# A change to a kernel

A Trainium2 kernel in Tile. Each change is traced through the code before it is run; then its result is given, and at the end why.

## The reference

~~~python
import numpy as np
def setup_inputs():
    batch, m, k, n = 16, 512, 1024, 768
    return {
        "x": np.random.randn(batch, m, k).astype(np.float32),
        "weight": np.random.randn(k, n).astype(np.float32),
        "sub_value": np.random.randn(batch, m, n).astype(np.float32),
    }
def reference(x: np.ndarray, weight: np.ndarray, sub_value: np.ndarray) -> np.ndarray:
    return (np.matmul(x, weight) - sub_value).astype(np.float32)
import numpy as _np_drawn
_drawn = setup_inputs
def setup_inputs():
    _np_drawn.random.seed(147538502)
    return _drawn()
~~~

## The kernel

This version passes the check below.

~~~python
from contextlib import ExitStack
import concourse.bass as bass
import concourse.tile as tile
from concourse import bass_utils, mybir
from concourse._compat import with_exitstack
from concourse.ordered_engine_set import OrderedEngineSet
P = 128
Q = 32
F32 = mybir.dt.float32
F16 = mybir.dt.float16
SEGMENTS = [(at, 8) for at in range(0, 64, 8)]
NX, NSO = 16, 32
N16, NXT, NPT, NPO = 4, 4, 2, 3
N16P, NXTP = 2, 1
TA = 2
CA = 2
LEAD_DVE = 7
LEAD_TURN = 5
EARLY = 4
PER = 6
HEAD = 3
ON_DVE = frozenset(range(10, 60, 6))
HEAD_SLOT = None
LOOP = (4, 6, 10)
TRANSFERS = [
    ('x', 0, 1), ('w', 0, 1), ('x', 1, 1), ('w', 1, 1), ('x', 2, 1), ('w', 2, 1),
    ('x', 3, 2), ('w', 3, 1), ('s', 0, 1), ('x', 5, 3), ('s', 1, 3), ('x', 8, 4),
    ('s', 4, 4), ('x', 12, 4), ('s', 8, 8), ('x', 16, 2), ('x', 18, 6), ('s', 16, 8),
    ('x', 24, 8), ('o', 0, 8), ('s', 24, 8), ('x', 32, 8), ('s', 32, 8), ('x', 40, 8),
    ('o', 8, 8), ('o', 16, 8), ('s', 40, 8), ('x', 48, 8), ('s', 48, 8), ('x', 56, 7), ('p', 63, 1),
    ('o', 24, 8), ('o', 32, 8), ('s', 56, 8), ('o', 40, 8), ('o', 48, 8), ('o', 56, 5),
    ('o', 61, 2), ('o', 63, 1),
]
PARTS = (121, 126), (0, 121), (126, 128)
class Queue:
    def __init__(self, nc, engine):
        self.nc, self.engine, self.ops, self.seen = nc, engine, [], {}
    def add(self, make, waits=(), then=None, always=False):
        need = []
        for sem, value in waits:
            if value > 0 and (always or self.seen.get(sem.name, 0) < value):
                self.seen[sem.name] = value
                need.append((sem, value))
        self.ops.append((make, need, then))
    def emit(self, ops, value=lambda sem, v: v, after=lambda sem: None):
        for make, need, then in ops:
            for sem, v in need[:-1]:
                self.engine.wait_ge(sem, value(sem, v))
                after(sem)
            ins = make()
            if need:
                sem, v = need[-1]
                ins.wait_op(sem, value(sem, v), "sem-ge")
                after(sem)
            if then:
                ins.then_inc(*then)
    def emit_loop(self, bodies):
        first, second = bodies[0], bodies[1]
        sems, firsts, steps = {}, {}, {}
        for one in bodies:
            assert [[s.name for s, _ in n] for _, n, _ in one] == [[s.name for s, _ in n] for _, n, _ in first]
        for make, need, then in first:
            for sem, v in need:
                sems[sem.name] = sem
                firsts.setdefault(sem.name, []).append(v)
        later = {}
        for make, need, then in second:
            for sem, v in need:
                later.setdefault(sem.name, []).append(v)
        grow = {s: later[s][0] - firsts[s][0] for s in firsts}
        for n, one in enumerate(bodies):
            at = {s: iter(v) for s, v in firsts.items()}
            for _, need, _ in one:
                for sem, v in need:
                    assert v == next(at[sem.name]) + n * grow[sem.name]
        for s, v in firsts.items():
            steps[s] = [b - a for a, b in zip(v, v[1:] + [v[0] + grow[s]])]
        regs = {s: self.engine.alloc_register(f"at_{s}") for s in sems}
        for s, r in regs.items():
            self.engine.reg_mov(r, firsts[s][0])
        left = {s: iter(v) for s, v in steps.items()}
        def after(sem):
            step = next(left[sem.name])
            if step:
                self.engine.reg_add(regs[sem.name], regs[sem.name], step)
        with self.nc.Fori(0, len(bodies), engines=OrderedEngineSet([self.engine.engine]), head_slot=HEAD_SLOT):
            self.emit(first, value=lambda sem, v: regs[sem.name], after=after)
@with_exitstack
def kernel_body(
    ctx: ExitStack,
    tc: tile.TileContext,
    x: bass.AP,
    weight: bass.AP,
    sub_value: bass.AP,
    out: bass.AP,
):
    nc = tc.nc
    x_flat = x.flatten_outer_dims()
    sub_flat = sub_value.flatten_outer_dims()
    out_flat = out.flatten_outer_dims()
    M_TOT, K = x_flat.shape
    _, N = weight.shape
    n_mt = M_TOT // P
    NS = N // 2
    KW = K // 2
    n_c = KW // P
    def view(flat, at, n):
        first, size = next(one for one in SEGMENTS if one[0] <= at < sum(one))
        assert at + n <= first + size
        rows = flat[first * P : (first + size) * P].rearrange("(p j) c -> p j c", p=P, j=size)
        return rows[:, at - first : at - first + n]
    w_c = weight.rearrange("(c p r) n -> c p r n", p=P, r=2)
    section = ctx.enter_context(ExitStack())
    section.enter_context(tc.tile_critical(no_gpsimd_drain=True))
    def sbuf(name, shape, dtype):
        return ctx.enter_context(nc.sbuf_tensor(name, shape, dtype)).ap()
    def psum(name, shape, dtype):
        return ctx.enter_context(nc.psum_tensor(name, shape, dtype)).ap()
    ident = sbuf("ident", [P, P], F32)
    ones = sbuf("ones", [P, Q], F32)
    along = sbuf("along", [P, Q], F32)
    across = sbuf("across", [P, Q], F32)
    w_sb = sbuf("w_sb", [P, n_c, 2, N], F16)
    x_ring = sbuf("x_ring", [P, NX, K], F32)
    so_ring = sbuf("so_ring", [P, NSO, N], F32)
    x16_b = sbuf("x16_b", [P, N16, K], F16)
    xt_b = sbuf("xt_b", [P, NXT, K], F16)
    x16p_b = sbuf("x16p_b", [P, N16P, 2, K], F16)
    xtp_b = sbuf("xtp_b", [P, NXTP, 2, K], F16)
    idle_w = sbuf("idle_w", [P, P], F16)
    stub = sbuf("stub", [P, 2], F16)
    mark = sbuf("mark", [P, 1], F32)
    idle_x = sbuf("idle_x", [P, 512], F16)
    pt_b = psum("pt_b", [P, NPT, K], F16)
    po_b = psum("po_b", [P, NPO, 2, 512], F32)
    counter = {}
    for name in ("ident", "idle", "w", "cast", "evac", "pair", "turn", "mul", "finish"):
        counter[name] = tc.alloc_semaphore(name)
    so_far = dict.fromkeys(counter, 0)
    def count(name):
        so_far[name] += 1
        return (counter[name], 1)
    sp, pe = Queue(nc, nc.sync), Queue(nc, nc.tensor)
    act, dve, pool = Queue(nc, nc.scalar), Queue(nc, nc.vector), Queue(nc, nc.gpsimd)
    pool.add(lambda: nc.gpsimd.memset(idle_w, 0.0), then=count("idle"))
    pool.add(lambda: nc.gpsimd.memset(idle_x, 0.0), then=count("idle"))
    dve.add(lambda: nc.vector.memset(ones, 1.0), then=count("ident"))
    dve.add(lambda: nc.vector.memset(ident, 0.0), then=count("ident"))
    dve.add(lambda: nc.vector.tensor_tensor_scan(
        out=along, data0=ones, data1=ones, initial=0.0, op0=mybir.AluOpType.mult, op1=mybir.AluOpType.add,
    ), waits=[(counter["ident"], 1)], then=count("ident"))
    dve.add(lambda: nc.vector.transpose(across, along), waits=[(counter["ident"], 3)], then=count("ident"))
    for a in range(P // Q):
        here = slice(a * Q, (a + 1) * Q)
        dve.add(lambda here=here: nc.vector.tensor_tensor(
            out=ident[here, here], in0=along[here], in1=across[here], op=mybir.AluOpType.is_equal,
        ), waits=[(counter["ident"], 4)], then=count("ident"))
    made = so_far["ident"]
    ready = (counter["pair"], counter["evac"])
    def loaded_matmul(out, weights, moving, start, stop):
        with nc.discard():
            full = nc.tensor.matmul(out, weights, moving, start=start, stop=stop).ins
        return nc.tensor.add_instruction(mybir.InstMatmult(
            name=nc.get_next_instruction_name(), engine=full.engine, ins=list(full.ins), outs=list(full.outs),
            start_tensor_calc=full.start_tensor_calc, stop_tensor_calc=full.stop_tensor_calc,
            tile_size=full.tile_size, tile_position=full.tile_position, ldweights=False,
        ))
    landed = {}
    cast_at, evac_at, pair_at, turn_at, mul_at, finish_at, w_at = {}, {}, {}, {}, {}, {}, {}
    slot = {}
    used = dict.fromkeys(("x16", "xt", "x16p", "xtp", "pt", "po"), 0)
    holder = {}
    def take(pool_name, n, mi):
        b = used[pool_name] % n
        used[pool_name] += 1
        slot[pool_name, mi] = b
        before = holder.get((pool_name, b))
        holder[pool_name, b] = mi
        return b, before
    todo = list(TRANSFERS)
    done = {"w": set(), "x": set(), "s": set(), "o": set(), "cast": set(), "finish": set()}
    staged = {}
    lanes = []
    of_x, of_s, of_o = {}, {}, {}
    known = set()
    def lane(tag):
        for one in lanes:
            if one["tags"] <= known:
                break
        else:
            one = {"sem": tc.alloc_semaphore(f"lane{len(lanes)}"), "value": 0, "tags": set()}
            lanes.append(one)
        one["value"] += 16
        one["tags"].add(tag)
        return one["sem"], one["value"]
    def issue():
        nonlocal known
        while todo:
            kind, at, n = todo[0]
            span = set(range(at, at + n))
            old = {t - NX if kind == "x" else t - NSO for t in span}
            need, by = {
                "w": (set(), "o"),
                "x": ({t for t in old if t >= 0}, "cast"),
                "p": ({at - NX}, "cast"),
                "s": ({t for t in old if t >= 0}, "o"),
                "o": (span, "finish"),
            }[kind]
            if not need <= done[by]:
                return
            todo.pop(0)
            done["x" if kind == "p" else kind] |= span
            if kind == "p":
                here, there = x_ring[:, at % NX], view(x_flat, at, 1)[:, 0]
                waits, landed["x", at] = [(counter["cast"], cast_at[at - NX]), *landed["x", at - 1]], []
                for low, high in PARTS:
                    sem = tc.alloc_semaphore(f"part{low}")
                    pool.add(lambda low=low, high=high, here=here, there=there: nc.gpsimd.dma_start(
                        out=here[low:high], in_=there[low:high], max_dma_last_dim=2048,
                    ), waits, (sem, 16))
                    landed["x", at].append((sem, 16))
                continue
            if kind == "w":
                first = NSO - 2 * (n_c - at)
                st = so_ring[:, first : first + 2]
                sem, value = lane((kind, at))
                sp.add(lambda st=st, at=at: nc.sync.dma_start(out=st, in_=w_c[at]), then=(sem, 16))
                for r in range(2):
                    dve.add(
                        lambda at=at, r=r, st=st: nc.vector.tensor_copy(out=w_sb[:, at, r], in_=st[:, r]),
                        waits=[(sem, value)], then=count("w"),
                    )
                    staged[first + r] = so_far["w"]
                w_at[at] = so_far["w"]
                continue
            ring, size, flat = {
                "x": (x_ring, NX, x_flat), "s": (so_ring, NSO, sub_flat), "o": (so_ring, NSO, out_flat)
            }[kind]
            here = ring[:, at % size : at % size + n]
            there = view(flat, at, n)
            waits = []
            if kind == "x" and need:
                waits.append((counter["cast"], max(cast_at[t] for t in need)))
                last = max(need, key=lambda t: cast_at[t])
                known |= {tag for t, tag in of_x.items() if t in cast_at and cast_at[t] <= cast_at[last]}
            if kind == "s":
                for t in need:
                    waits += landed["o", t]
                    known.add(of_o[t])
                for t in span:
                    if t % NSO in staged:
                        waits.append((counter["w"], staged.pop(t % NSO)))
                        known |= {("w", c) for c in w_at if w_at[c] <= waits[-1][1]}
            if kind == "o":
                waits.append((counter["finish"], max(finish_at[t] for t in need)))
                known |= {of_s[t] for t in finish_at if finish_at[t] <= max(finish_at[u] for u in need)}
            sem, value = lane((kind, at))
            for t in span:
                landed[kind, t] = [(sem, value)]
                {"x": of_x, "s": of_s, "o": of_o}[kind][t] = (kind, at)
            if kind == "o":
                here, there = there, here
            sp.add(lambda here=here, there=there: nc.sync.dma_start(out=here, in_=there), waits, (sem, 16))
    def cast(mi):
        assert mi in done["x"]
        done["cast"].add(mi)
        x_in = x_ring[:, mi % NX]
        first = mi - mi % 2
        waits = list(landed["x", mi])
        if first in ON_DVE:
            if mi == first:
                b, before = take("x16p", N16P, mi)
                if before is not None:
                    waits.append((counter["pair"], pair_at[before]))
            to = x16p_b[:, slot["x16p", first], mi - first]
        else:
            b, before = take("x16", N16, mi)
            if before is not None:
                waits.append((counter["turn"], turn_at[before]))
            to = x16_b[:, b]
        act.add(lambda: nc.scalar.copy(out=to, in_=x_in), waits, count("cast"))
        cast_at[mi] = so_far["cast"]
        issue()
    def transposes(mi):
        def one(c):
            def f():
                waits = []
                if c == 0:
                    b, before = take("pt", NPT, mi)
                    waits.append((counter["cast"], cast_at[mi]))
                    if before is not None:
                        waits.append((counter["evac"], evac_at[before]))
                b = slot["pt", mi]
                words = pt_b[:, b].bitcast(F32)[:, c * P : (c + 1) * P]
                from_ = x16_b[:, slot["x16", mi]].bitcast(F32)[:, c * P : (c + 1) * P]
                last = c == n_c - 1
                pe.add(lambda: nc.tensor.transpose(words, from_, ident), waits, count("turn") if last else None)
                if last:
                    turn_at[mi] = so_far["turn"]
                    waits = [(counter["turn"], turn_at[mi])]
                    if mi - mi % 2 == EARLY:
                        if mi == EARLY:
                            take("xtp", NXTP, mi)
                        to = xtp_b[:, slot["xtp", EARLY], mi - EARLY]
                    else:
                        d, before = take("xt", NXT, mi)
                        if before is not None:
                            waits.append((counter["mul"], mul_at[before]))
                        to = xt_b[:, d]
                    act.add(lambda: nc.scalar.copy(out=to, in_=pt_b[:, b]), waits, count("evac"))
                    evac_at[mi] = so_far["evac"]
            return f
        return [one(c) for c in range(n_c)]
    def transposes_dve(mi):
        x16 = x16p_b[:, slot["x16p", mi]].bitcast(F32).rearrange("p j (c q) -> p (j c) q", c=n_c)
        blocks = [(a, b) for a in range(P // Q) for b in range(P // Q)]
        def one(n, a, b):
            def f():
                waits = []
                if n == 0:
                    d, before = take("xtp", NXTP, mi)
                    waits.append((counter["cast"], cast_at[mi + 1]))
                    if before is not None:
                        waits.append((counter["mul"], mul_at[before + 1]))
                xt = xtp_b[:, slot["xtp", mi]].bitcast(F32).rearrange("p j (c m) -> p (j c) m", c=n_c)
                last = n == len(blocks) - 1
                dve.add(lambda: nc.vector.transpose(
                    xt[b * Q : (b + 1) * Q, :, a * Q : (a + 1) * Q],
                    x16[a * Q : (a + 1) * Q, :, b * Q : (b + 1) * Q],
                ), waits, count("pair") if last else None)
                if last:
                    pair_at[mi] = so_far["pair"]
            return f
        return [one(n, a, b) for n, (a, b) in enumerate(blocks)]
    def matmuls(mi, c):
        first = mi - mi % 2
        on_dve = first in ON_DVE or first == EARLY
        waits = []
        if c == 0:
            b, before = take("po", NPO, mi)
            if on_dve:
                waits.append((counter["pair"], pair_at[first]))
            if not on_dve:
                waits.append((counter["evac"], evac_at[mi]))
            elif mi == first:
                waits.append((counter["evac"], evac_at[mi + 1 if mi == EARLY else mi - 1]))
            if before is not None:
                waits.append((counter["finish"], finish_at[before]))
        if mi < HEAD:
            waits.append((counter["w"], w_at[c]))
        xt = xtp_b[:, slot["xtp", first], mi - first] if on_dve else xt_b[:, slot["xt", mi]]
        po = po_b[:, slot["po", mi]]
        for r in range(2):
            weights = xt[:, 2 * P * c + r : 2 * P * (c + 1) : 2]
            pe.add(lambda weights=weights: nc.tensor.ldweights(weights, tile_position=(0, 0)), [w for w in waits if w[0] in ready])
            waits = [w for w in waits if w[0] not in ready]
            for h in range(2):
                last = c == n_c - 1 and r == 1 and h == 1
                pe.add(lambda r=r, h=h, weights=weights: loaded_matmul(
                    po[:, h, :NS],
                    weights,
                    w_sb[:, c, r, h * NS : (h + 1) * NS],
                    start=(c == 0 and r == 0),
                    stop=(c == n_c - 1 and r == 1),
                ), waits, count("mul") if last else None)
                waits = []
        if c == n_c - 1:
            mul_at[mi] = so_far["mul"]
    def finish(mi):
        assert mi in done["s"]
        done["finish"].add(mi)
        o = so_ring[:, mi % NSO].rearrange("p (h n) -> p h n", h=2)
        po = po_b[:, slot["po", mi]]
        dve.add(lambda: nc.vector.tensor_tensor(
            out=o, in0=po[:, :, :NS], in1=o, op=mybir.AluOpType.subtract
        ), [*landed["s", mi], (counter["mul"], mul_at[mi])], count("finish"))
        finish_at[mi] = so_far["finish"]
        issue()
    issue()
    def idle(n):
        pe.add(lambda: nc.tensor.ldweights(idle_w, tile_position=(0, 0)), [(counter["idle"], 2)])
        for _ in range(n):
            pe.add(lambda: loaded_matmul(po_b[:, NPO - 1, 0], idle_w, idle_x, start=True, stop=True))
    def lead(mi):
        return LEAD_DVE if mi - mi % 2 in ON_DVE else TA + CA
    def transpose_tile(mi):
        for f in transposes(mi):
            f()
    idle(13)
    cast(0)
    pe.add(lambda: loaded_matmul(po_b[:, NPO - 1, 0], idle_w, idle_x, start=True, stop=True), [(counter["ident"], made)])
    transpose_tile(0)
    idle(5)
    matmuls(0, 0)
    cast(1)
    transpose_tile(1)
    idle(4)
    matmuls(0, 1)
    matmuls(1, 0)
    matmuls(1, 1)
    cast(2)
    transpose_tile(2)
    idle(3)
    matmuls(0, 2)
    matmuls(1, 2)
    for c in range(3):
        matmuls(2, c)
    cast(3)
    transpose_tile(3)
    for mi in range(HEAD):
        matmuls(mi, 3)
        finish(mi)
    cast(HEAD + 1)
    transpose_tile(HEAD + 1)
    ahead = HEAD + TA
    if EARLY is not None:
        cast(HEAD + 2)
        tr = transposes(HEAD + 2)
        for c in range(n_c):
            matmuls(HEAD, c)
            for f in tr[2 * c : 2 * c + 2] if c < 2 else []:
                f()
        finish(HEAD)
        ahead += 1
    if EARLY is not None:
        pool.add(lambda: nc.gpsimd.memset(mark, 0.0), [(counter["evac"], evac_at[EARLY + 1])], count("pair"))
        pair_at[EARLY] = so_far["pair"]
    for mi in range(ahead, n_mt):
        if mi - lead(mi) <= HEAD:
            cast(mi)
    waiting = []
    marks = {}
    for mi in range(HEAD + (EARLY is not None), n_mt):
        marks[mi] = len(pe.ops)
        if LOOP and mi >= LOOP[0] and (mi - LOOP[0]) % LOOP[1] == 0 and mi <= LOOP[0] + LOOP[1] * LOOP[2]:
            pe.seen.clear()
        t = mi + TA
        tr = transposes(t) if ahead <= t < n_mt and t - t % 2 not in ON_DVE else []
        for c in range(n_c):
            matmuls(mi, c)
            if tr:
                tr[c]()
        for t in range(max(mi, ahead), n_mt + 2 * (EARLY is not None)):
            if t - (lead(t) if t < n_mt else LEAD_DVE) == mi:
                cast(t) if t < n_mt else act.add(
                    lambda t=t: nc.scalar.copy(out=stub[:, t - n_mt : t - n_mt + 1], in_=ident[:, :1]), [(counter["ident"], made)], count("cast")
                )
        finish(mi)
        if mi + LEAD_TURN in ON_DVE:
            waiting += transposes_dve(mi + LEAD_TURN)
        for f in waiting[:PER]:
            f()
        del waiting[:PER]
    assert not todo
    marks[n_mt] = len(pe.ops)
    for q in (sp, pool, act, dve):
        q.emit(q.ops)
    first, size, times = LOOP
    pe.emit(pe.ops[: marks[first]])
    ends = [marks[first + size * n] for n in range(times + 1)]
    pe.emit_loop([pe.ops[a:b] for a, b in zip(ends, ends[1:])])
    pe.emit(pe.ops[ends[-1] :])
    left = [one for one in lanes if not one["tags"] <= known]
    last = next(one for one in left if of_o[n_mt - 1] in one["tags"])
    for one in left:
        if one is not last:
            nc.sync.wait_ge(one["sem"], one["value"])
    section.close()
    with tc.tile_critical(sync_engine=mybir.EngineType.SP, no_gpsimd_drain=True):
        nc.sync.wait_ge(last["sem"], last["value"])
_INS = ['x', 'weight', 'sub_value']
_OUTS = [((16, 512, 768), 'float32')]
def kernel(**inputs):
    import numpy as _np
    import concourse.bacc as _bacc
    import concourse.tile as _tile
    from concourse import mybir as _mybir
    from concourse.bass_utils import run_bass_kernel_spmd as _run
    nc = _bacc.Bacc("TRN2", target_bir_lowering=False, num_devices=1)
    arrays, args = {}, []
    for name in _INS:
        a = _np.ascontiguousarray(inputs[name])
        if a.dtype.kind in "iu":
            a = a.astype(_np.int64)
        arrays[f"in_{name}_dram"] = a
        args.append(nc.dram_tensor(f"in_{name}_dram", a.shape, _mybir.dt.from_np(a.dtype), kind="ExternalInput").ap())
    for i, (shape, dtype) in enumerate(_OUTS):
        dt = _mybir.dt.from_np(_np.dtype(dtype))
        args.append(nc.dram_tensor(f"out_{i}_dram", shape, dt, kind="ExternalOutput").ap())
    with _tile.TileContext(nc) as tc:
        kernel_body(tc, *args)
    r = _run(nc, [arrays], core_ids=[0])
    got = tuple(r.results[0][f"out_{i}_dram"] for i in range(len(_OUTS)))
    return got[0]
~~~

## The check

Each version is built for the chip and then run in the instruction-level simulator with its race detector on. The run must end, and the outputs must be finite and agree with the reference within bounds. A version can fail by a data race, a semaphore race, a deadlock, NaN or inf, wrong values, a read of memory that it has not written, or a refusal by the build. The simulator fills memory that was never written with NaN and refuses most reads of bytes that still belong to an earlier tile. Tile gives a tile its slot at its first write; tiles of one tag take their slots in the order in which the code first writes them, while other ready work may be reordered; a deadlock over slots is found when the kernel is built. The race detector takes semaphore waits and drains, with what follows from them, as order. Queue order serves between TensorE's matmuls and transposes, except in the row-tile case below; on another engine it does not order a compute instruction's write after an earlier compute instruction's read, whatever the distance. It also counts as data races, when nothing orders them, two engines on one PSUM bank and 32-partition quadrant, reads included; two matmuls from different row tiles of one tiling mode into one bank and quadrant; and two Pool instructions in which different Q7 cores both read or both write the same 16 partitions, the cores being counted from each operand's start partition. A wait on an engine's compute instruction covers its earlier compute instructions. Most reads of SBUF or PSUM bytes last written under another tensor's name are refused, padding included.

## Change 1, to the kernel above

~~~diff
--- before.py
+++ after.py
@@ -27,11 +27,12 @@
     ('x', 3, 2), ('w', 3, 1), ('s', 0, 1), ('x', 5, 3), ('s', 1, 3), ('x', 8, 4),
     ('s', 4, 4), ('x', 12, 4), ('s', 8, 8), ('x', 16, 2), ('x', 18, 6), ('s', 16, 8),
     ('x', 24, 8), ('o', 0, 8), ('s', 24, 8), ('x', 32, 8), ('s', 32, 8), ('x', 40, 8),
-    ('o', 8, 8), ('o', 16, 8), ('s', 40, 8), ('x', 48, 8), ('s', 48, 8), ('x', 56, 7), ('p', 63, 1),
+    ('o', 8, 8), ('o', 16, 8), ('s', 40, 8), ('x', 48, 8), ('s', 48, 8), ('x', 56, 5), ('p', 61, 3),
     ('o', 24, 8), ('o', 32, 8), ('s', 56, 8), ('o', 40, 8), ('o', 48, 8), ('o', 56, 5),
     ('o', 61, 2), ('o', 63, 1),
 ]
-PARTS = (121, 126), (0, 121), (126, 128)
+PARTS_AFTER = 53
+PARTS = (116, 121), (0, 56), (121, 128), (56, 116)
 class Queue:
     def __init__(self, nc, engine):
         self.nc, self.engine, self.ops, self.seen = nc, engine, [], {}
@@ -183,6 +184,7 @@
     lanes = []
     of_x, of_s, of_o = {}, {}, {}
     known = set()
+    later = {}
     def lane(tag):
         for one in lanes:
             if one["tags"] <= known:
@@ -198,11 +200,11 @@
         while todo:
             kind, at, n = todo[0]
             span = set(range(at, at + n))
-            old = {t - NX if kind == "x" else t - NSO for t in span}
+            old = {t - NX if kind in "xp" else t - NSO for t in span}
             need, by = {
                 "w": (set(), "o"),
                 "x": ({t for t in old if t >= 0}, "cast"),
-                "p": ({at - NX}, "cast"),
+                "p": (old, "cast"),
                 "s": ({t for t in old if t >= 0}, "o"),
                 "o": (span, "finish"),
             }[kind]
@@ -211,14 +213,16 @@
             todo.pop(0)
             done["x" if kind == "p" else kind] |= span
             if kind == "p":
-                here, there = x_ring[:, at % NX], view(x_flat, at, 1)[:, 0]
-                waits, landed["x", at] = [(counter["cast"], cast_at[at - NX]), *landed["x", at - 1]], []
-                for low, high in PARTS:
-                    sem = tc.alloc_semaphore(f"part{low}")
-                    pool.add(lambda low=low, high=high, here=here, there=there: nc.gpsimd.dma_start(
-                        out=here[low:high], in_=there[low:high], max_dma_last_dim=2048,
-                    ), waits, (sem, 16))
-                    landed["x", at].append((sem, 16))
+                here, there = x_ring[:, at % NX : at % NX + n], view(x_flat, at, n)
+                parts = [(tc.alloc_semaphore(f"part{low}"), 16) for low, _ in PARTS]
+                for t in span:
+                    landed["x", t] = parts
+                def own(here=here, there=there, n=n, parts=parts):
+                    for (low, high), part in zip(PARTS, parts):
+                        pool.add(lambda low=low, high=high: nc.gpsimd.dma_start(
+                            out=here[low:high], in_=there[low:high], max_dma_last_dim=2 * n * K,
+                        ), [(counter["cast"], cast_at[PARTS_AFTER])], part)
+                later[PARTS_AFTER] = own
                 continue
             if kind == "w":
                 first = NSO - 2 * (n_c - at)
@@ -280,6 +284,7 @@
             to = x16_b[:, b]
         act.add(lambda: nc.scalar.copy(out=to, in_=x_in), waits, count("cast"))
         cast_at[mi] = so_far["cast"]
+        later.pop(mi, lambda: None)()
         issue()
     def transposes(mi):
         def one(c):
~~~

### Trace

1. The diff, hunk by hunk.
- Hunk 1: `('x', 56, 7), ('p', 63, 1)` becomes `('x', 56, 5), ('p', 61, 3)`. Tiles 61..63 of x now come from the GpSimd queue into `x_ring` slots 13..15. `PARTS_AFTER = 53` is new, and `PARTS` has four partition ranges.
- Hunk 2: a new dict `later`.
- Hunk 3: `old` uses `NX` for kind "p", and the "p" entry needs `old` in `done["cast"]`.
- Hunk 4: `here` and `there` span n = 3 tiles. There are four `part` semaphores, and `landed["x", t] = parts`. The DMAs are deferred into `own`, wait on `cast_at[53]` only, and use `max_dma_last_dim=2 * n * K`. The wait on `landed["x", at - 1]` is removed.
- Hunk 5: `cast` calls `later.pop(mi, ...)()` after setting `cast_at[mi]` and before `issue()`.

2. Coverage. Sorted, the ranges are (0,56), (56,116), (116,121), (121,128): all 128 partitions, no overlap, sizes 56, 60, 5, 7. The names part116, part0, part121, part56 are distinct. `view(x_flat, 61, 3)` finds segment (56, 8), asserts 64 <= 64, and returns `rows[:, 5:8]`, shape [128, 3, 1024]. `here` is `x_ring[:, 13:16]`, the same shape. `('x', 56, 5)` gives `rows[:, 0:5]` into slots 8..12. `cast` reads `x_ring[:, mi % NX]`, so tile 61 reads slot 13, which holds j = 5. Every element lands once, in the right slot.

3. Is `later[53]` set before `cast(53)` pops it? If not, the DMAs would never be emitted and `cast(61)` would wait for ever. `lead` is 7 for the pairs starting at 10, 16, ..., 58 and 4 otherwise. Tile 53 belongs to pair 52, so it is cast at mi = 49, as it is also 53 − 4 = 49 for a normal tile: one `t` loop at mi = 49 casts only t with t − lead(t) = 49. Candidates are 53 (lead 7 gives 46, not 49) and 56 (lead 4 gives 52). Neither matches.

4. Correction of step 3: tile 53 has lead 7 only, so `cast(53)` is built at mi = 46. The entry `('p', 61, 3)` must be popped by then. Its need is {45, 46, 47}. Tile 45 (pair 44, normal) is cast at mi = 41, tile 46 at 39, tile 47 at 40. The entries ahead of it in `todo`:
- `('o', 16, 8)`: finish 23, at mi = 23.
- `('s', 40, 8)`: o 8..15, already done.
- `('x', 48, 8)`: casts 32..39. Tile 39 is cast at mi = 35, the latest.
- `('s', 48, 8)`: o 16..23, done.
- `('x', 56, 5)`: casts 40..44. 40 at mi = 33, 41 at 34, 42 at 38, 43 at 39, 44 at 40.

So "p" pops inside `cast(45)` at mi = 41, five trips before `cast(53)`. `own` runs once, at mi = 46, with `cast_at[53]` already set on the line above.

5. Write after read on slots 13..15. The previous tenants are tiles 45, 46, 47, read by `nc.scalar.copy(out=to, in_=x_in)` on ScalarE at mi = 41, 39, 40. The DMAs wait on `(counter["cast"], cast_at[53])`. All increments of "cast" come from ScalarE compute instructions, and the check states that a wait on an engine's compute instruction covers its earlier compute instructions. Cast 53 stands later in `act.ops` than all three, so the overwrite is ordered after those reads. The landing of tiles 45..47 by `('x', 40, 8)` precedes those casts through `landed`, which orders write after write too.

6. The three DMAs without a wait. `Queue.add` keeps a wait only while `seen` is below the value, so only part116 carries `wait_op(cast)`. The other three follow it on the GpSimd queue. The Trainium skill, "DMA: Bandwidth & Descriptors", states that DMA engines do not wait on semaphores and that any wait happens on the issuing sequencer before dispatch. The wait therefore holds the sequencer, and the DMAs behind it are issued after it is met. No completion order among the four is claimed or needed, since their partitions are disjoint.

7. The removed wait on `landed["x", at - 1]`. It ordered the parts after the sync DMA for slots 8..14. That DMA now writes slots 8..12 only, disjoint from 13..15. Did `known` rest on that wait? The "p" branch ends in `continue` and never touches `known`. For `('x', 56, 5)`, `last` is 44, and `known` gains the x tags whose cast precedes cast 44. Those casts waited on their lanes, and the sync DMA waits on `cast_at[44]`, so a reused lane has no increment in flight. Lanes left unknown are waited on by `nc.sync.wait_ge` at the end.

8. Read after write. `cast(61)` at mi = 57 takes `list(landed["x", 61])`: four waits at 16, three as `wait_ge`, one on the copy. Casts 62 and 63 (mi = 58, 59) find them in `act.seen` and follow on the same engine behind those waits. Each part semaphore gets one DMA and is waited at 16, so no other increment can meet the wait. The neighbour on the pool queue is the `mark` memset, which touches other bytes.

9. Deadlock. Cast 53 waits on the lane of `('x', 48, 8)` and on `pair_at[before]` for `x16p` taken at cast 52. Neither depends on the pool DMAs. The "pair" increment from the `mark` memset precedes the DMAs on the pool queue and waits only on `evac_at[5]`. No cycle passes through the parts.

10. The PE loop. The order of `cast` calls is unchanged, so `cast_at`, `evac_at`, `pair_at` and `finish_at` keep their values and the asserts in `emit_loop` see the same numbers. The entries after "p" pop at mi = 41 rather than at cast 47 plus cast 46 of the old schedule, where `('x', 56, 7)` also needed cast 45 at mi = 41. The popping point is the same. `assert mi in done["x"]` holds for 58 (mi = 51) and 61..63.

11. Legality of the DMA. It is a plain fp32 copy from DRAM to SBUF, with the partition taken from dim 0. Per partition both sides are one run of 3 × 1024 × 4 = 12288 bytes. `max_dma_last_dim` is 6144 against 2048 for a 4096-byte row before: half a row in both cases if it counts bytes, above the row if it counts elements. The Trainium skill does not say what the argument counts or what bounds it. At two descriptors per partition there are about 256 per side, far from any overflow. One more semaphore is allocated, small against the 256 on the core, of which some are reserved.

12. Weighing. No fault follows from the printed lines. The riskiest new access is the write of `x_ring[:, 13:16]` over tiles 45..47, closed by `[(counter["cast"], cast_at[PARTS_AFTER])]`. The registration of `later[53]` at mi = 41 precedes its pop at mi = 46. What remains open is the builder's treatment of `max_dma_last_dim=6144`, which no printed line shows to be refused. The forecast is a pass.

Verdict before the run: it passes the check (chance of passing: 88 in 100).

### Result

The version passed the check. It also gave the right result on a Trainium2 chip.

## Why change 1 passed

A near version failed with a semaphore race:

~~~text
SemaphoreRace: Pool (I-106) waits for semaphore $113 lane4 >= 49, which can be met part-way through SP (I-89) (incremented it to 48), SP (I-93) (incremented it to 64): on hardware the wait may pass before all of it has landed.
~~~

From that version to this one:

~~~diff
--- before.py
+++ after.py
@@ -32,4 +32,5 @@
     ('o', 61, 2), ('o', 63, 1),
 ]
+PARTS_AFTER = 53
 PARTS = (116, 121), (0, 56), (121, 128), (56, 116)
 class Queue:
@@ -184,4 +185,5 @@
     of_x, of_s, of_o = {}, {}, {}
     known = set()
+    later = {}
     def lane(tag):
         for one in lanes:
@@ -213,14 +215,13 @@
             if kind == "p":
                 here, there = x_ring[:, at % NX : at % NX + n], view(x_flat, at, n)
-                sem, value = landed["x", at - 1][0]
-                waits, parts = [(counter["cast"], max(cast_at[t] for t in need)), (sem, value - 15)], []
-                for low, high in PARTS:
-                    sem = tc.alloc_semaphore(f"part{low}")
-                    pool.add(lambda low=low, high=high, here=here, there=there: nc.gpsimd.dma_start(
-                        out=here[low:high], in_=there[low:high], max_dma_last_dim=2 * n * K,
-                    ), waits, (sem, 16))
-                    parts.append((sem, 16))
+                parts = [(tc.alloc_semaphore(f"part{low}"), 16) for low, _ in PARTS]
                 for t in span:
                     landed["x", t] = parts
+                def own(here=here, there=there, n=n, parts=parts):
+                    for (low, high), part in zip(PARTS, parts):
+                        pool.add(lambda low=low, high=high: nc.gpsimd.dma_start(
+                            out=here[low:high], in_=there[low:high], max_dma_last_dim=2 * n * K,
+                        ), [(counter["cast"], cast_at[PARTS_AFTER])], part)
+                later[PARTS_AFTER] = own
                 continue
             if kind == "w":
@@ -284,4 +285,5 @@
         act.add(lambda: nc.scalar.copy(out=to, in_=x_in), waits, count("cast"))
         cast_at[mi] = so_far["cast"]
+        later.pop(mi, lambda: None)()
         issue()
     def transposes(mi):
~~~

The riskiest access is the GpSimd write of `x_ring` slots 13..15 over tiles 45, 46, 47. `[(counter["cast"], cast_at[PARTS_AFTER])]` orders it: casts 46, 47, 45 are built at mi = 39, 40, 41 and cast 53 at mi = 46, all on ScalarE, and the check lets a wait on an engine's compute instruction cover its earlier compute instructions. `later[PARTS_AFTER] = own` is set at mi = 41, before `later.pop` at mi = 46. Each `part` semaphore has one DMA and is waited at 16.

The near version guarded the same overwrite with `max(cast_at[t] for t in need)` but added `(sem, value - 15)` on the lane of `landed["x", at - 1]`. That gives 64 − 15 = 49, the message's `lane4 >= 49`; I-93 is likely the `('x', 56, 5)` load. The Trainium skill, "DMA: Bandwidth & Descriptors", states that only the full 16 means all data landed, which agrees with the message. The kernel before the change waited on that lane at its full value, which protected it. Here the lane wait is gone, at no cost to order: that load fills slots 8..12 only. By the same disjointness the partial wait likely guarded no data; the near version on a chip is not run.

The trace in hindsight. The forecast was right. Step 5 decided it, with steps 4, 7 and 8 closing the deferred emission, the removed lane wait and the full-16 waits. Step 3 is false in "it is cast at mi = 49": tile 53 has lead 7, so mi = 46, as step 4 corrected. Step 9 is false in "Cast 53 waits on ... `pair_at[before]`": that wait stands under `if mi == first`, so cast 52 holds it. The lane wait is not on cast 53 either: cast 48 carries it, and `act.seen` drops it after that. The no-cycle finding stands, since both casts precede cast 53 on ScalarE. Step 10 is false in "The entries after "p" pop at mi = 41": only `('o', 24, 8)`, `('o', 32, 8)` and `('s', 56, 8)` do, because `('o', 40, 8)` needs finish 47; that the popping points are unchanged stands. Step 11's "about 256 per side" rested on the guess that `max_dma_last_dim` counts bytes. The build, the simulator pass and the chip run settle that 6144 is accepted and copies correctly, not what it counts.

To carry over. When a change retimes a DMA by swapping its waits, check that the new wait follows every reader of the ring slots it overwrites, and that any wait meant to show that a DMA's data landed is at that DMA's full increment (16 for each DMA here), not part-way, with no other DMA in flight on that semaphore that could fill the count.
